# A change to a kernel

A Trainium2 kernel in raw Bass. Each change is traced through the code before it is run; then its result is given, and at the end why.

## The inputs

From the reference program:

~~~python
D_MODEL = 1024
BATCH = 1
SEQ = 256
DEPTH = 2
N_NSA_HEADS = 8
N_NSA_KV = 2
NSA_GROUP = N_NSA_HEADS // N_NSA_KV
N_SB_HEADS = 4
N_FOX_HEADS = 4
HEAD_DIM = D_MODEL // (N_NSA_HEADS + N_SB_HEADS + N_FOX_HEADS)
MIX_WIDTH = (N_NSA_HEADS + N_SB_HEADS + N_FOX_HEADS) * HEAD_DIM
ROPE_DIM = HEAD_DIM // 4
ROPE_THETA = 500000.0
CMP_BLOCK = 32
CMP_STRIDE = 16
CMP_HIDDEN = HEAD_DIM
SEL_BLOCK = 64
SEL_TOPK = 16
WINDOW = 512
Q_BLOCK = 128
SEL_Q_BLOCK = 32
MEM_LEN = 256
N_MEM_HEADS = 4
MEM_HEAD_DIM = 64
D_FF = 2816
CONV_WIDTH = 3
EPS = 1e-6
NSA_Q = N_NSA_HEADS * HEAD_DIM
NSA_KV = N_NSA_KV * HEAD_DIM
NSA_GATES = 3 * N_NSA_HEADS
SB_W = N_SB_HEADS * HEAD_DIM
FOX_W = N_FOX_HEADS * HEAD_DIM
IN_COLS = NSA_Q + 6 * NSA_KV + NSA_GATES + 3 * SB_W + 3 * FOX_W + N_FOX_HEADS
GRID_W = 64
CTX_LEN = 256
N_MIXERS = 2
RET_HEADS = 4
RET_QK_DIM = D_MODEL // RET_HEADS
RET_V_DIM = 2 * D_MODEL // RET_HEADS
RET_CHUNK = 128
DECAY_EXP_FWD = 5.0
DECAY_EXP_BWD = 5.5
def setup_inputs(seed=0):
    out = dict(first_inputs(seed))
    for name, value in second_inputs(seed + 1).items():
        if name != "x":
            out[name + "_2"] = value
    return out
def setup_inputs(seed=0):
    import zlib
    import numpy as np
    out = dict(_drawn_inputs(seed))
    spreads = {}
    factors = {'norm_mix': 3.144,
     'b_forget': 3.522,
     'cmp_pe_k': 8.0,
     'norm_cross': 8.0,
     'norm_mem': 8.0,
     'conv_b': 4.748,
     'norm_mix_2': 3.9,
     'norm_ffn_2': 6.535,
     'final_norm_2': 2.715}
    for name, (base, spread) in spreads.items():
        noise = np.random.default_rng([zlib.crc32(name.encode()), seed]).standard_normal(out[name].shape)
        drawn = base * np.exp(spread * noise) if base else spread * noise
        out[name] = __import__('jax').numpy.asarray(drawn.astype(out[name].dtype))
    for name, factor in factors.items():
        out[name] = (out[name] * factor).astype(out[name].dtype)
    return out
~~~

## The kernel

This version passes the check below. Parts that the changes do not touch are left out, as marked.

~~~python
import numpy as np
from contextlib import ExitStack
import concourse.bass as bass
from concourse import mybir
S = 256
D = 1024
KB = D // 128
DEPTH = 2
DH = 64
D_FF = 2816
FB = D_FF // 128
NC_BLK = 16
# ... lines 13 to 56 left out
V_CW = _take(DEPTH * 2 * FB * 3)
# ... lines 58 to 131 left out
class Chain:
    def __init__(self, eng, sem):
        self.eng, self.sem, self.n, self.i, self.per = eng, sem, 0, None, 0
    def value(self):
        return self.n if self.i is None else self.i * self.per + self.n
    def link(self, ins):
        ins.then_inc(self.sem, 1)
        self.n += 1
        self.eng.wait_ge(self.sem, self.value())
# ... lines 141 to 145 left out
def transformer(nc, xT_d, memT_d, ctxT_d, cond_d, stream_d, vecs_d, const_d, rope1_d, rope2_d, decay_d,
                gw_d, w1_d, w2_d, out_d):
# ... lines 148 to 150 left out
    with ctx:
        def sb(name, shape, dt=F32):
            return ctx.enter_context(nc.sbuf_tensor(name, shape, dt))
        def sem(name):
            return ctx.enter_context(nc.semaphore(name))
# ... lines 156 to 162 left out
        scr2 = sb("scr2", [128, 4, S])
        rms = sb("rms", [128, S])
        rstd = sb("rstd", [128, S])
        rstd_m = sb("rstd_m", [128, S])
# ... lines 167 to 172 stand in the diff
        gw = sb("gw", [128, KB, 28])
        gwh = sb("gwh", [128, KB, 28], F32R)
        gwl = sb("gwl", [128, KB, 28], F32R)
        gates = sb("gates", [128, 2, 24])
# ... lines 177 to 181 left out
        w2 = sb("w2", [64, 2, DH])
# ... lines 183 to 228 left out
        acc = [ctx.enter_context(nc.psum_tensor(f"acc{i}", [128, 512], F32)) for i in range(4)]
        proj = [ctx.enter_context(nc.psum_tensor(f"proj{i}", [128, 512], F32)) for i in range(2)]
        ob = [ctx.enter_context(nc.psum_tensor(f"ob{i}", [128, 512], F32)) for i in range(2)]
        misc = ob[1]
# ... lines 233 to 236 left out
        in_x, in_x2, in_mem, in_vec, in_ones, in_const, in_ctx = (
            sem(n) for n in ("in_x", "in_x2", "in_mem", "in_vec", "in_ones", "in_const", "in_ctx"))
        in_rope1, in_rope2, in_gw, in_w1v, in_w1k, in_w2 = (
            sem(n) for n in ("in_rope1", "in_rope2", "in_gw", "in_w1v", "in_w1k", "in_w2"))
        in_decay = [sem("in_decay0"), sem("in_decay1")]
        arrived = [sem(f"arrived{r}") for r in range(RING)]
        loaded = sem("loaded")
        consumed = sem("consumed")
        wh_ready = sem("wh_ready")
        mm_done = sem("mm_done")
        bank_free = [sem("bank_free0"), sem("bank_free1")]
        sq_ready, sq_used, rms_ready = sem("sq_ready"), sem("sq_used"), sem("rms_ready")
        t_ready, nh_ready, nl_ready = sem("t_ready"), sem("nh_ready"), sem("nl_ready")
        x_ready = sem("x_ready")
        a_chain, v_chain, p_chain = sem("a_chain"), sem("v_chain"), sem("p_chain")
        setup_a, setup_v, setup_p = sem("setup_a"), sem("setup_v"), sem("setup_p")
        gwh_ready, gwl_ready, gate_mm, gates_ready, fa_ready, fl_ready, fw_ready, cc_mm, cc_ready = (
            sem(n) for n in ("gwh_ready", "gwl_ready", "gate_mm", "gates_ready", "fa_ready", "fl_ready", "fw_ready", "cc_mm", "cc_ready"))
        rope_mm, cos_done, rope_done = sem("rope_mm"), sem("cos_done"), sem("rope_done")
        turn_mm, turned = sem("turn_mm"), sem("turned")
        kb_ready, part_mm, part_ready, hid_mm, hid_ready, cmp_mm, kc_ready, vc_ready, zero_ready = (
            sem(n) for n in ("kb_ready", "part_mm", "part_ready", "hid_mm", "hid_ready", "cmp_mm", "kc_ready", "vc_ready", "zero_ready"))
        cs_mm, cs_ready, ce_ready, pc_ready, pct_mm, pct_ready = (
            sem(n) for n in ("cs_mm", "cs_ready", "ce_ready", "pc_ready", "pct_mm", "pct_ready"))
        sc_ready, max_ready, exp_ready, p_ready, t_mm, pt_ready, pv_done = (
            sem(n) for n in ("sc_ready", "max_ready", "exp_ready", "p_ready", "t_mm", "pt_ready", "pv_done"))
        ln_ready, sp_ready, cut_ready = (sem(n) for n in ("ln_ready", "sp_ready", "cut_ready"))
        oh_ready, ol_ready = sem("oh_ready"), sem("ol_ready")
        tap_ready, silu_ready, prod_ready, fh_ready, fl2_ready = (
            sem(n) for n in ("tap_ready", "silu_ready", "prod_ready", "fh_ready", "fl2_ready"))
        in_cond, mod_ready, ret_sc, ret_w, ret_o, ret_sq, ret_ms, ret_rms, ret_t, ret_h, ret_l = (
# ... lines 268 to 273 stand in the diff
            for j in range(4):
                for g in range(2):
                    for branch in (1, 2):
                        out.append(dict(kind="soft", b=j, g=g, q=P[64 * g:64 * g + 64, j, :],
                                        k=P[64 * g:64 * g + 64, 8 + branch, :], v=2 * (branch - 1),
# ... lines 279 to 285 left out
        def units_memory():
            return finish([dict(kind="full", b=h // 2, g=h % 2, q=mq[64 * (h % 2):64 * (h % 2) + 64, h // 2, :],
                                k=mk[64 * (h % 2):64 * (h % 2) + 64, h // 2, :], v=2 * (h // 2), gate=None, first=True)
                           for h in range(4)])
        def finish(units):
            for n, u in enumerate(units):
                u["ends"] = n + 1 == len(units) or units[n + 1]["b"] != u["b"]
                u["starts"] = n == 0 or units[n - 1]["b"] != u["b"]
            return units
        def count(units, kinds):
            return sum(u["kind"] in kinds for u in units)
# ... lines 297 to 302 left out
        def loop(eng, steps, step, chain=None, per=0, peel=False):
# ... lines 304 to 314 left out
        def _(sp):
# ... lines 316 to 350 left out
        def _(act):
# ... lines 352 to 354 left out
            def split(r, s):
                act.wait_ge(loaded, r + 1)
                A(WH[:, s, :], ring[:, r % RING, :], ACT.Copy).then_inc(wh_ready, 1)
            def weights(k, evac=None, per=0, peel=False, before=None, tail=None, after=None):
                st = TABLE[k]
                def step(i, last):
                    for s in range(2):
# ... lines 362 to 364 left out
                        if before:
                            before(i, s)
# ... lines 367 to 380 left out
            def upper(step, count):
                act.wait_ge(prod_ready, count)
                A(FH[:, step, :], prod[:], ACT.Copy).then_inc(fh_ready, 1)
            def copy_to(dst, scale=1.0):
                def evac(i, s):
                    A(dst(i * 2 + s), proj[s][:, 0:S], ACT.Copy, scale=scale).then_inc(bank_free[s], 1)
# ... lines 387 to 423 left out
            def x_is(count):
                act.wait_ge(x_ready, count)
            def attend(units):
                u0, U = n["u"], len(units)
                def exps(v):
                    u, un = u0 + v, units[v]
                    if un["kind"] == "stick":
                        act.wait_ge(sc_ready, u + 1)
                        act.wait_ge(t_mm, u - 1)
                        p = scr1[:, 2 * (u % 2):2 * (u % 2) + 2, :].rearrange("p a n -> p (a n)")[:, 0:384]
                        chain.link(A(p, acc[u % 2][:, 0:384], ACT.Abs))
                        chain.link(A(p, p, ACT.Exp, scale=-1.0))
                        A(p, p, ACT.Ln, bias=1.0).then_inc(ln_ready, 1)
                        n["stick"] += 1
                        return
                    act.wait_ge(max_ready, n["soft"] + 1)
                    if u >= 2:
                        act.wait_ge(t_mm, u - 1)
                    for qt, (c, w) in enumerate(((0, 256), (256, 256)) if un["kind"] == "full" else ((0, 128), (128, 256))):
                        ins = A(scr1[:, 2 * (u % 2):2 * (u % 2) + 2, :].rearrange("p a n -> p (a n)")[:, c:c + w],
                                acc[u % 2][:, c:c + w], ACT.Exp, bias=nmax[:, u % 2, qt:qt + 1],
                                accum_out=sums[:, u % 2, qt:qt + 1])
                    ins.then_inc(exp_ready, 1)
                    n["soft"] += 1
                def turned_copy(v):
                    u, un = u0 + v, units[v]
                    act.wait_ge(t_mm, u + 1)
                    if u >= 2:
                        act.wait_ge(pv_done, u - 1)
                    w = 512 if un["kind"] == "full" else 384
                    dst = scr2[:, 2 * (u % 2):2 * (u % 2) + 2, :].rearrange("p a n -> p (a n)")[:, 0:w]
                    if un["kind"] == "stick":
                        A(dst, acc[u % 2][:, 0:w], ACT.Exp).then_inc(pt_ready, 1)
                    else:
                        A(dst, acc[2 + u % 2][:, 0:w], ACT.Copy).then_inc(pt_ready, 1)
                def out_block(v):
                    act.wait_ge(pv_done, u0 + v + 1)
                    A(AH[:, units[v]["b"], 0, :], ob[n["o"] % 2][:, 0:S], ACT.Copy).then_inc(oh_ready, 1)
                    n["o"] += 1
                exps(0)
                for v in range(U):
                    if v + 1 < U:
                        exps(v + 1)
                    turned_copy(v)
                    if v and units[v - 1]["ends"]:
                        out_block(v - 1)
                out_block(U - 1)
                n["u"] += U
# ... lines 472 to 477 stand in the diff
                        square(x, 0, kb)
                    act.wait_ge(in_x2, 16)
# ... lines 480 to 498 stand in the diff
                    A(mqkb[:], const[:, C_MQK:C_MQK + 128], ACT.Copy)
                    A(mkqb[:], const[:, C_MKQ:C_MKQ + 128], ACT.Copy)
                def memory_squares(step):
                    if step == 0:
                        act.wait_ge(in_mem, 16)
# ... lines 504 to 509 stand in the diff
                        for kb in (2 * step - 4, 2 * step - 3):
                            high(n["split"], kb, sel=1)
                weights(k0, copy_to(lambda j: P[:, j, :], DH ** -0.5), after=memory_squares if i == 0 else None)
                weights(k0 + 1, copy_to(lambda j: P[:, 8 + j, :]), after=memory_high)
                n["split"] += 1
                def mem_kv(step, s):
                    A((mk if step == 0 else mq)[:, s, :], proj[s][:, 0:S], ACT.Copy).then_inc(bank_free[s], 1)
# ... lines 517 to 526 left out
                for t, (dst, bank) in enumerate(((Vt[:, 0:4, :], proj[0]), (Vt[:, 4:8, :], proj[1]), (Vt[:, 8:12, :], ob[0]),
                                                 (Vm[:], acc[0]))):
                    act.wait_ge(turn_mm, 4 * i + t + 1)
                    A(dst, bank[:].rearrange("p (a n) -> p a n", a=4), ACT.Copy).then_inc(turned, 1)
# ... lines 531 to 536 left out
                A(CC[:], misc[:, 0:S], ACT.Copy).then_inc(cc_ready, 1)
# ... lines 538 to 543 left out
                A(csum[:, 0, :], proj[0][:, 0:DH], ACT.Copy).then_inc(part_ready, 1)
                act.wait_ge(part_mm, 2 * i + 2)
                A(csum[:, 1, :], proj[1][:, 0:DH], ACT.Copy).then_inc(part_ready, 1)
                act.wait_ge(hid_mm, 2 * i + 1)
                A(hidv[:], acc[0][0:64, 0:2 * NC_BLK].rearrange("p (g n) -> p g n", g=2).unsqueeze(2).to_broadcast([64, 2, 8, NC_BLK]),
                  ACT.Silu).then_inc(hid_ready, 1)
                act.wait_ge(hid_mm, 2 * i + 2)
                A(hidk[:], acc[1][0:64, 0:2 * NC_BLK].rearrange("p (g n) -> p g n", g=2), ACT.Silu).then_inc(hid_ready, 1)
                act.preload_act_table_set("natural_log_exp_and_others")
                act.wait_ge(cmp_mm, 2 * i + 2)
                A(kcmp[:], misc[:, 0:NC_BLK], ACT.Copy).then_inc(kc_ready, 1)
# ... lines 555 to 557 left out
                A(PcT[:], proj[1][:, 0:S], ACT.Copy).then_inc(pct_ready, 1)
                attend(units_first())
# ... lines 560 to 563 left out
                attend(units_memory())
# ... lines 565 to 567 left out
                def up(step, s):
# ... lines 569 to 572 left out
                    w2 = vecs[:, bass.ds(V_CW + i * 2 * FB * 3 + 2 * 2 * FB + j, 1)]
# ... lines 574 to 576 left out
                    A(cv[:, s, :], proj[s][:, 0:S], ACT.Identity, bias=cb, scale=w2).then_inc(tap_ready, 1)
# ... lines 578 to 584 left out
                weights(k0 + 6, up_upper, peel=True, before=up)
# ... lines 586 to 590 left out
            def second_ffn(k, layer, first):
                norm(x, shift=mod_of(layer, 3), squared=True)
                q = n["q"] + 1
                def swiglu(step, s):
                    if s == 0:
                        A(cv[:, 0, :], proj[0][:, 0:S], ACT.Silu).then_inc(bank_free[0], 1)
                    else:
                        act.wait_ge(bank_free[1], step + (q + 1))
                        A(FH[:, step, :], prod[:], ACT.Copy).then_inc(fh_ready, 1)
# ... lines 600 to 613 left out
            def gate(i, s):
                A(G2[:, i * 2 + s, :], proj[s][:, 0:S], ACT.Silu).then_inc(bank_free[s], 1)
            act.preload_act_table(ACT.Silu)
            weights(K + 1, gate)
            def keys(i, s):
                A(K2[:, i * 2 + s, :], proj[s][:], ACT.Copy, scale=256 ** -0.5).then_inc(bank_free[s], 1)
            weights(K + 2, keys)
            def values(i, s):
                act.wait_ge(turn_mm, i * 2 + (4 * DEPTH + s - 1))
                A(scr1[:, 2 * s:2 * s + 2, :].rearrange("p a n -> p (a n)"), proj[s][:], ACT.Copy).then_inc(bank_free[s], 1)
# ... lines 624 to 626 left out
            for h in range(RET_HEADS):
# ... lines 628 to 631 left out
                o = ob if h % 2 == 0 else proj
# ... lines 633 to 636 left out
                A(rms[:], acc[2][:, 0:S], ACT.Sqrt, bias=eps, scale=1.0 / 512).then_inc(ret_rms, 1)
                act.wait_ge(ret_t, h + 1)
                A(AH[:, 2 * h:2 * h + 2, :, :].rearrange("p a b n -> p (a b) n"), G2[:, 4 * h:4 * h + 4, :], ACT.Copy).then_inc(ret_h, 1)
# ... lines 640 to 645 left out
            def conv_in(i, s):
                if s == 0:
                    act.wait_ge(bank_free[1], i + (q + 1))
                    A(cv[:, 0, :], proj[0][:, 0:S], ACT.Copy).then_inc(bank_free[0], 1)
# ... lines 650 to 652 left out
            def conv_gate(i, s):
                A(cv[:, s, :], CU[:, i * 2 + s, 1:S + 1], ACT.Copy,
                  scale=vecs[:, bass.ds(i * 2 + (V_CW2 + KB + s), 1)]).then_inc(tap_ready, 1)
            def conv_upper(i, s):
                act.wait_ge(bank_free[s], i + (q2 + 2))
                A(FH[:, i * 2 + s, :], prod[:], ACT.Copy).then_inc(fh_ready, 1)
            weights(K + 8, conv_upper, before=conv_gate)
# ... lines 660 to 664 left out
        def _(dve):
            V = nc.vector
            chain = Chain(dve, v_chain)
            n = dict(norm=0, split=0, q=0, u=0, soft=0, stick=0, o=0, tap=0, pair=0, gated=0, x=0, bank=0)
            def split(r, p, s):
                dve.wait_ge(wh_ready, p + 1)
                V.tensor_tensor(WL[:, s, :], ring[:, r % RING, :], WH[:, s, :].bitcast(F32), ALU.subtract).then_inc(consumed, 1)
# ... lines 672 to 680 left out
            def residual(gate):
                for b in range(4):
                    n["bank"] += 1
                    dve.wait_ge(bank_done, n["bank"])
                    if gate is None:
                        V.tensor_tensor(x[:, 2 * b:2 * b + 2, :], x[:, 2 * b:2 * b + 2, :],
                                        acc[b][:].rearrange("p (a n) -> p a n", a=2), ALU.add).then_inc(x_ready, 1)
                        n["x"] += 1
                        continue
                    for kb in (2 * b, 2 * b + 1):
                        V.scalar_tensor_tensor(out=x[:, kb, :], in0=acc[b][:, kb % 2 * S:kb % 2 * S + S], scalar=gate[:, kb:kb + 1],
# ... lines 692 to 694 left out
            def weights(k, evac=None, per=0, peel=False, before=None, gate=None, into_x=False, after=None):
                st = TABLE[k]
                def part(i, last):
# ... lines 698 to 702 left out
                    for s in range(2):
                        if last and s == 1 and into_x:
                            residual(gate)
                        if before:
                            dve.wait_ge(mm_done, i * 2 + (st["p0"] + s + 1))
                            before(i, s)
# ... lines 709 to 712 left out
                        if evac:
                            if not before:
# ... lines 715 to 739 left out
            def lower(step, count):
                dve.wait_ge(fh_ready, count)
                V.tensor_tensor(FL[:, step, :], prod[:], FH[:, step, :].bitcast(F32), ALU.subtract).then_inc(fl2_ready, 1)
# ... lines 743 to 751 left out
            def low(m, kb, sel=0, shift=None):
                dve.wait_ge(nh_ready, 8 * m + kb + 1)
                hi = AH[:, kb, sel, :].bitcast(F32)
                if shift is None:
                    V.tensor_tensor(AL[:, kb, sel, :], scr2[:, kb % 4, :], hi, ALU.subtract).then_inc(nl_ready, 1)
                else:
                    V.scalar_tensor_tensor(out=AL[:, kb, sel, :], in0=scr2[:, kb % 4, :], scalar=shift[:, kb:kb + 1],
                                           in1=hi, op0=ALU.add, op1=ALU.subtract).then_inc(nl_ready, 1)
# ... lines 760 to 774 left out
            def attend(units):
                u0, U = n["u"], len(units)
# ... lines 777 to 779 left out
                def first(v):
                    u, un = u0 + v, units[v]
# ... lines 782 to 784 left out
                    for qt, (c, w) in enumerate(((0, 256), (256, 256)) if un["kind"] == "full" else ((0, 128), (128, 256))):
                        ins = V.tensor_reduce(nmax[:, u % 2, qt:qt + 1], acc[u % 2][:, c:c + w], AX.X, ALU.max, negate=True)
                    ins.then_inc(max_ready, 1)
                def second(v):
                    u, un = u0 + v, units[v]
                    if un["kind"] == "stick":
                        dve.wait_ge(ln_ready, n["stick"] + 1)
                        V.scalar_tensor_tensor(out=prob(u)[:, 0:384], in0=acc[u % 2][:, 0:384], scalar=0.0, in1=prob(u)[:, 0:384],
# ... lines 793 to 806 left out
                def out_block(v):
                    dve.wait_ge(oh_ready, n["o"] + 1)
                    b = units[v]["b"]
                    V.tensor_tensor(AL[:, b, 0, :], ob[n["o"] % 2][:, 0:S], AH[:, b, 0, :].bitcast(F32), ALU.subtract).then_inc(ol_ready, 1)
                    n["o"] += 1
                first(0)
                for v in range(U):
# ... lines 814 to 816 left out
                    if v >= 2 and units[v - 2]["ends"]:
                        out_block(v - 2)
                for v in (U - 2, U - 1):
                    if units[v]["ends"]:
# ... lines 821 to 826 left out
            for i in range(DEPTH):
                k0 = i * len(FIRST)
                if i == 0:
                    dve.wait_ge(in_vec, 16)
                    split(0, 0, 0)
                    dve.wait_ge(in_x, 16)
                    dve.wait_ge(in_x2, 16)
# ... lines 834 to 844 stand in the diff
                        for kb in (2 * step - 6, 2 * step - 5):
                            low(m, kb, sel=1)
                    if 1 <= step <= 4:
                        for kb in (2 * step - 2, 2 * step - 1):
                            scaled(m, memT, vecs[:, V_MEM + i * KB:V_MEM + (i + 1) * KB], kb, rstd_m)
# ... lines 850 to 859 left out
                chain.link(V.scalar_tensor_tensor(out=fw[:, :, 32:36], in0=fu[:], scalar=0.0, in1=fl[:], op0=ALU.min, op1=ALU.subtract))
                V.tensor_scalar(fw[:, :, 0:4], fw[:, :, 32:36], -1.0, None, ALU.mult).then_inc(fw_ready, 1)
                for part, (b0, nb, banks) in enumerate(((0, 4, (0, 1)), (8, 3, (2, 3)))):
                    dve.wait_ge(rope_mm, 2 * i + part + 1)
                    for c, bank in enumerate(banks):
                        w = min(2, nb - 2 * c)
                        V.tensor_tensor(scr1[:, 2 * c:2 * c + w, :], acc[bank][:, 0:w * S].rearrange("p (a n) -> p a n", a=w),
# ... lines 867 to 873 left out
                V.tensor_tensor(VCb[:].rearrange("p j (g e) -> p j g e", g=2),
                                ob[0][:, 0:128].rearrange("p (g e) -> p g e", g=2).unsqueeze(1).to_broadcast([128, 4, 2, 64]),
# ... lines 876 to 878 left out
                for g in range(2):
                    chain.link(V.tensor_tensor(cs[:, :, 4 * g:4 * g + 4, :],
                                               proj[g][:, 0:128].rearrange("p (t h n) -> p t h n", t=2, h=4),
# ... lines 882 to 885 left out
                V.tensor_tensor(cs[:], cs[:], cmx[:].unsqueeze(3).to_broadcast([128, 2, 8, NC_BLK]), ALU.subtract).then_inc(cs_ready, 1)
# ... lines 887 to 892 left out
                attend(units_first())
# ... lines 894 to 897 left out
                attend(units_memory())
# ... lines 899 to 902 left out
                def up(step, s):
# ... lines 904 to 906 left out
                    chain.link(V.scalar_tensor_tensor(out=cv[:, s, 1:S], in0=proj[s][:, 0:S - 1], scalar=vecs[:, bass.ds(j + (cw + 2 * FB), 1)],
                                                      in1=cv[:, s, 1:S], op0=ALU.mult, op1=ALU.add))
                    V.scalar_tensor_tensor(out=cv[:, s, 2:S], in0=proj[s][:, 0:S - 2], scalar=vecs[:, bass.ds(j + cw, 1)],
# ... lines 910 to 919 left out
                weights(k0 + 6, up_lower, per=2, peel=True, before=up)
# ... lines 921 to 943 left out
            def second_ffn(k, layer):
# ... lines 945 to 947 left out
                def product(step, s):
# ... lines 949 to 952 left out
                    V.tensor_tensor(prod[:], cv[:, 0, :], proj[1][:, 0:S], ALU.mult).then_inc(bank_free[1], 1)
# ... lines 954 to 956 left out
                weights(k, swiglu, before=product)
# ... lines 958 to 967 left out
            def turned_out(i, s, m):
                dve.wait_ge(turn_mm, m)
                V.tensor_copy(V2[:, :, bass.ds(i * 256 + s * 128, 128)], acc[s][:].rearrange("p (a n) -> p a n", a=4)).then_inc(turned_v, 1)
# ... lines 971 to 987 left out
            for what in (Q2, K2):
                for h in range(RET_HEADS):
                    dve.wait_ge(rope_mm, 2 * DEPTH + rot + 1)
                    sc = scr2[:, 2 * (rot % 2):2 * (rot % 2) + 2, :]
                    chain.link(V.tensor_tensor(sc, acc[2 + rot % 2][:].rearrange("p (a n) -> p a n", a=2),
# ... lines 993 to 997 left out
            def decayed(h):
# ... lines 999 to 1002 left out
                for b in range(2):
                    V.tensor_tensor(scr1[:, 2 * b:2 * b + 2, :].rearrange("p a n -> p (a n)"), acc[b][:],
                                    D2[:, h % 2, 512 * b:512 * b + 512], ALU.mult).then_inc(ret_w, 1)
            decayed(0)
            for h in range(RET_HEADS):
                o = ob if h % 2 == 0 else proj
# ... lines 1009 to 1020 left out
                V.tensor_tensor(AL[:, 2 * h:2 * h + 2, :, :].rearrange("p a b n -> p (a b) n"), g4, hi.bitcast(F32),
                                ALU.subtract).then_inc(ret_l, 1)
# ... lines 1023 to 1029 left out
            def conv_in(i, s):
                if s == 1:
                    dve.wait_ge(bank_free[0], i + (q + 2))
                    V.tensor_tensor(CU[:, i, 1:S + 1], cv[:, 0, :], proj[1][:, 0:S], ALU.mult).then_inc(bank_free[1], 1)
# ... lines 1034 to 1036 left out
            def conv_gate(i, s):
# ... lines 1038 to 1042 left out
                V.tensor_tensor(prod[:], cv[:, s, :], proj[s][:, 0:S], ALU.mult).then_inc(bank_free[s], 1)
            def conv_lower(i, s):
                dve.wait_ge(fh_ready, i * 2 + (n["gated"] + s + 1))
                V.tensor_tensor(FL[:, i * 2 + s, :], prod[:], FH[:, i * 2 + s, :].bitcast(F32), ALU.subtract).then_inc(fl2_ready, 1)
                dve.wait_ge(fl2_ready, i * 2 + (n["gated"] + s + 1))
            weights(K + 8, conv_lower, per=4, before=conv_gate)
            n["gated"] += 8
            weights(K + 9, gate=mod_of(1, 2), into_x=True)
            second_ffn(K + 10, 1)
            norm(x, vecs[:, V_FINAL:V_FINAL + KB], final=(ybuf, y_ready))
# ... lines 1053 to 1058 stand in the diff
                if i:
                    pool.wait_ge(mm_done, TABLE[i * len(FIRST)]["p0"])
                G.memset(rows_k[:], 0.0).then_inc(zero_ready, 1)
                pool.wait_ge(nl_ready, 8 * (4 * i + 2))
                G.memset(scr2[:], 0.0).then_inc(zero_ready, 1)
                pool.wait_ge(zero_ready, 2 * i + 2)
                def compressed_rows(which, blk, out):
                    pe0 = V_PE + (2 * i + which) * CMP_L
                    for g in range(2):
                        own = slice(64 * g, 64 * g + 64)
                        src = P[own, blk, :].rearrange("p (n r) -> p r n", r=16)
                        for half in range(2):
                            ins = G.tensor_tensor(out[own, 16 * half:16 * half + 16, NC_BLK * g:NC_BLK * g + N_CMP], src[:, :, half:half + N_CMP],
# ... lines 1072 to 1074 left out
                    pool.wait_ge(kb_ready, 8 * i + (4 if which else 8))
# ... lines 1076 to 1078 left out
                for part, (b0, nb) in enumerate(((0, 4), (8, 3))):
                    pool.wait_ge(rope_mm, 2 * i + part + 1)
                    G.tensor_tensor(P[:, b0:b0 + nb, :], P[:, b0:b0 + nb, :],
# ... lines 1082 to 1084 left out
                u0 = i * (len(units_first()) + len(units_memory()))
                for v, un in enumerate(units_first()):
                    if un["kind"] == "stick":
# ... lines 1088 to 1091 left out
                        G.affine_select(out=d, in_=d, pattern=[[0, 2], [1, 128]], compare_op=ALU.is_gt, fill=0.0,
# ... lines 1093 to 1096 left out
            for what in (Q2, K2):
                for h in range(RET_HEADS):
                    pool.wait_ge(rope_mm, 2 * DEPTH + rot + 1)
                    G.tensor_tensor(what[:, 2 * h:2 * h + 2, 0:S], what[:, 2 * h:2 * h + 2, 0:S],
# ... lines 1101 to 1103 left out
            G.memset(CU[:, :, 0:1], 0.0).then_inc(p_chain, 1)
            G.memset(CU[:, :, S + 1:S + 2], 0.0).then_inc(p_chain, 1)
            pool.wait_ge(p_chain, links + 2)
            pool.sem_inc(setup_p, 1)
        @block.tensor
        def _(pe):
            T = nc.tensor
# ... lines 1111 to 1116 stand in the diff
                return WL[:, s, 128 * t:128 * t + 128]
            def sum_squares(kb):
                pe.wait_ge(sq_ready, 8 * n["norm"] + kb + 1)
                mm(misc[:, 0:S], ones, scr1[:, kb % 4, :], kb == 0, kb == KB - 1).then_inc(sq_used, 1)
            def norm(split=True):
# ... lines 1122 to 1127 stand in the diff
                q = n["q"] + 1
                normed = 8 * (n["split"] - 1)
                def step(i):
                    for s in range(2):
                        pe.wait_ge(wh_ready, i * 2 + (st["p0"] + s + 1))
                        pe.wait_ge(bank_free[s], i + q)
                        for kb in range(KB):
                            mm(proj[s][:, 0:w], upper(s, kb), hi(kb), kb == 0, False)
                            mm(proj[s][:, 0:w], upper(s, kb), lo(kb), False, False)
                        pe.wait_ge(consumed, piece_place(st, i, s) + 1)
                        for kb in range(KB):
                            ins = mm(proj[s][:, 0:w], lower(s, kb), hi(kb), False, kb == KB - 1)
                        ins.then_inc(mm_done, 1)
                def first_step():
# ... lines 1142 to 1144 left out
                    for kb in range(KB):
                        pe.wait_ge(nh_ready, normed + kb + 1)
                        for s in range(2):
                            mm(proj[s][:, 0:w], upper(s, kb), hi(kb), kb == 0, False)
                        pe.wait_ge(nl_ready, normed + kb + 1)
                        for s in range(2):
                            mm(proj[s][:, 0:w], upper(s, kb), lo(kb), False, False)
                    for s in range(2):
                        pe.wait_ge(consumed, piece_place(st, 0, s) + 1)
                        for kb in range(KB):
                            ins = mm(proj[s][:, 0:w], lower(s, kb), hi(kb), False, kb == KB - 1)
# ... lines 1156 to 1170 left out
            def add(k, hi, lo, after_first=None):
                st = TABLE[k]
                def half(t):
                    return acc[t // 2][:, t % 2 * S:t % 2 * S + S]
# ... lines 1175 to 1184 left out
                def last_step(i, first):
# ... lines 1186 to 1201 left out
                    pe.wait_ge(bank_done, n["bank"] + 4)
                    pe.sem_inc(mm_done, 1)
                    n["bank"] += 4
# ... lines 1205 to 1210 left out
                    with pe.Fori(1, st["steps"] - 1) as i:
                        step(i, False)
                    last_step(st["steps"] - 1, False)
            def add_gated(k, done, blocks):
                pe.wait_ge(fl2_ready, done + 2)
                add(k, lambda s0, s: FH[:, s0 * 2 + s, :], lambda s0, s: FL[:, s0 * 2 + s, :],
                    after_first=lambda: pe.wait_ge(fl2_ready, done + blocks))
            def attend(units, before=None):
                u0, U = n["u"], len(units)
                softs = [n["soft"] + sum(w["kind"] != "stick" for w in units[:v + 1]) for v in range(U)]
                def flat(buf, u):
                    return buf[:, 2 * (u % 2):2 * (u % 2) + 2, :].rearrange("p a n -> p (a n)")
                def scores(v):
                    u, un = u0 + v, units[v]
                    bank = acc[u % 2]
                    if v >= 2:
                        if units[v - 2]["kind"] == "stick":
# ... lines 1228 to 1231 left out
                    if un["kind"] == "stick":
                        mm(bank[:, 0:256], k[:, 0:128], q, True, False)
                        mm(bank[:, 256:384], k[:, 128:256], q[:, 128:256], False, False).then_inc(sc_ready, 1)
                        return
                    for qt, (c, w) in enumerate(((0, 256), (256, 256)) if un["kind"] == "full" else ((0, 128), (128, 256))):
                        ins = mm(bank[:, c:c + w], q[:, 128 * qt:128 * qt + 128], k[:, 0:w], True, un["kind"] == "full")
                        if un["kind"] == "fox":
                            h = un["h"]
                            mm(bank[:, c:c + w], const[:, C_ID + h:C_ID + h + 1].to_broadcast([128, 128]), CC[:, 0:w], False, False)
                            mm(bank[:, c:c + w], CC[:, 128 * qt:128 * qt + 128],
                               const[:, C_ID + 32 + h:C_ID + 33 + h].to_broadcast([128, w]), False, False)
                        if un["kind"] != "full":
                            ins = mm(bank[:, c + w - 128:c + w], identb[:], mqkb[:], False, True)
                    ins.then_inc(sc_ready, 1)
                def turn(v):
                    u, un = u0 + v, units[v]
                    if un["kind"] == "stick":
                        pe.wait_ge(cut_ready, sum(w["kind"] == "stick" for w in units[:v + 1]) + n["stick"])
                        sp = flat(scr1, u)
                        mm(acc[u % 2][:, 0:256], const[:, C_NTRI:C_NTRI + 128], sp[:, 0:256], False, False)
                        mm(acc[u % 2][:, 128:256], const[:, C_NONE:C_NONE + 128], sp[:, 256:384], False, False)
                        mm(acc[u % 2][:, 256:384], const[:, C_NTRI:C_NTRI + 128], sp[:, 256:384], False, False)
                        mm(acc[u % 2][:, 0:128], identb[:], mkqb[:], False, False)
                        mm(acc[u % 2][:, 256:384], identb[:], mkqb[:], False, True).then_inc(t_mm, 1)
# ... lines 1256 to 1260 left out
                    for src, dst in blocks:
                        ins = T.transpose(acc[2 + u % 2][:, dst:dst + 128], flat(scr1, u)[:, src:src + 128], ident)
                    ins.then_inc(t_mm, 1)
                def values(v):
                    u, un = u0 + v, units[v]
                    bank = ob[(n["o"]) % 2]
                    if un["starts"]:
                        if n["o"] >= 2:
                            pe.wait_ge(ol_ready, n["o"] - 1)
                        if before:
                            before(un, bank)
# ... lines 1272 to 1275 left out
                    mm(bank[g:g + 64, 0:256], vt[:, un["v"], g:g + 64], pt[:, 0:256], un["first"], False)
                    if un["kind"] == "full":
                        ins = mm(bank[g:g + 64, 0:256], vt[:, un["v"] + 1, g:g + 64], pt[:, 256:512], False, True)
                    else:
                        ins = mm(bank[g:g + 64, 128:256], vt[:, un["v"] + 1, g:g + 64], pt[:, 256:384], False, True)
                    ins.then_inc(pv_done, 1)
                    if un["ends"]:
                        n["o"] += 1
                scores(0)
                scores(1)
                for v in range(U):
                    turn(v)
                    if v + 2 < U:
                        scores(v + 2)
                    values(v)
                n["u"] += U
# ... lines 1292 to 1297 stand in the diff
            XM = lambda buf: (lambda kb: buf[:, kb, :, :].rearrange("p a n -> p (a n)"))
            for i in range(DEPTH):
                k0 = i * len(FIRST)
                norm()
                def memory_sums(step):
# ... lines 1303 to 1315 left out
                pe.wait_ge(gwl_ready, i + 1)
                if i == 0:
                    pe.wait_ge(in_const, 16)
                for t in range(2):
                    for kb in range(KB):
                        a, b = AH[:, kb, 0, 128 * t:128 * t + 128], AL[:, kb, 0, 128 * t:128 * t + 128]
                        dst = misc[:, 28 * t:28 * t + 28]
                        mm(dst, a, gwh[:, kb, :], kb == 0, False)
                        mm(dst, a, gwl[:, kb, :], False, False)
                        ins = mm(dst, b, gwh[:, kb, :], False, kb == KB - 1)
# ... lines 1326 to 1328 left out
                for t, bank in enumerate((proj[0], proj[1], ob[0], acc[0])):
                    for c in range(4):
                        blk = 4 * t + c
                        src = mq[:, c // 2, 128 * (c % 2):128 * (c % 2) + 128] if t == 3 else \
                            P[:, 16 + blk // 2, 128 * (blk % 2):128 * (blk % 2) + 128]
                        ins = T.transpose(bank[:, 128 * c:128 * c + 128], src, ident)
                    ins.then_inc(turn_mm, 1)
                pe.wait_ge(turned, 4 * i + 4)
                for part, blocks in enumerate((((0, 0), (1, 0), (2, 1), (3, 1)), ((8, 2), (9, 2), (10, 3)))):
# ... lines 1338 to 1343 stand in the diff
                mm(misc[:, 128:256], fw[:, 0, :], ones, True, False)
                mm(misc[:, 128:256], fw[:, 1, :], tri, False, True).then_inc(cc_mm, 1)
                def partial_sums(turn, rows, weights, bank):
                    pe.wait_ge(in_w1k if turn else in_w1v, 32 * (i + 1))
                    pe.wait_ge(kb_ready, 8 * i + 4 * (turn + 1))
                    for l in range(CMP_L):
                        t = 32 * (l % 4)
                        ins = mm(bank[t:t + 32, 0:DH], rows[:, l, :], weights[:, l, :], l < 4, l >= CMP_L - 4)
                    ins.then_inc(part_mm, 1)
                def hidden(turn, bank):
# ... lines 1354 to 1359 stand in the diff
                hidden(1, acc[1])
                pe.wait_ge(in_w2, 32 * (i + 1))
                pe.wait_ge(hid_ready, 2 * i + 1)
                for g in range(2):
                    ins = mm(ob[0][:, 64 * g:64 * g + 64], hidv[:, g, :, :].rearrange("p h n -> p (h n)"), w2[:, 1, :], True, True)
# ... lines 1365 to 1367 left out
                for g in range(2):
                    ins = mm(misc[64 * g:64 * g + 64, 0:NC_BLK], w2[:, 0, :], hidk[:, g, :], True, True)
                ins.then_inc(cmp_mm, 1)
                pe.wait_ge(kc_ready, i + 1)
                pe.wait_ge(rope_done, 2 * i + 1)
                for t in range(2):
                    for h in range(8):
                        g, j = h // 4, h % 4
# ... lines 1376 to 1381 stand in the diff
                ins.then_inc(pct_mm, 1)
                def compressed(un, bank):
                    if un["b"] < 4:
                        pe.wait_ge(pct_ready, i + 1)
                        pe.wait_ge(vc_ready, i + 1)
                        mm(bank[:, 0:S], VCb[:, un["b"], :], PcT[:], True, False)
                attend(units_first(), compressed)
                pe.wait_ge(ol_ready, n["o"] - KB + 2)
                add(k0 + 3, lambda s0, s: AH[:, s0 * 2 + s, 0, :], lambda s0, s: AL[:, s0 * 2 + s, 0, :],
                    after_first=lambda: pe.wait_ge(ol_ready, n["o"]))
                norm()
                make(k0 + 4, X(AH), X(AL), fresh=True)
                pe.wait_ge(bank_free[0], n["q"] + 1)
                pe.wait_ge(bank_free[1], n["q"] + 1)
                attend(units_memory())
                pe.wait_ge(ol_ready, n["o"])
                add(k0 + 5, lambda s0, s: AH[:, s0 * 2 + s, 0, :], lambda s0, s: AL[:, s0 * 2 + s, 0, :])
                norm()
                make(k0 + 6, X(AH), X(AL), fresh=True)
                add_gated(k0 + 7, FB * i, FB)
            K = DEPTH * len(FIRST)
            def second_ffn(k, gated):
# ... lines 1404 to 1412 left out
            def turn_values(s, m):
                if m is not None:
                    pe.wait_ge(turned_v, m)
                for c in range(4):
                    src = scr1[:, 2 * s + c // 2, 128 * (c % 2):128 * (c % 2) + 128]
                    ins = T.transpose(acc[s][:, 128 * c:128 * c + 128], src, ident)
# ... lines 1419 to 1421 left out
            def values_step(i, first):
                for s in range(2):
                    pe.wait_ge(wh_ready, i * 2 + (st["p0"] + s + 1))
                    pe.wait_ge(bank_free[s], i + q)
                    for kb in range(KB):
                        mm(proj[s][:], upper(s, kb), XM(AH)(kb), kb == 0, False)
                        mm(proj[s][:], upper(s, kb), XM(AL)(kb), False, False)
                    pe.wait_ge(consumed, piece_place(st, i, s) + 1)
                    for kb in range(KB):
                        ins = mm(proj[s][:], lower(s, kb), XM(AH)(kb), False, kb == KB - 1)
# ... lines 1432 to 1436 left out
            with pe.Fori(2, 8) as i:
                for s in range(2):
                    pe.wait_ge(wh_ready, i * 2 + (st["p0"] + s + 1))
                    pe.wait_ge(bank_free[s], i + q)
                    for kb in range(KB):
                        mm(proj[s][:], upper(s, kb), XM(AH)(kb), kb == 0, False)
                        mm(proj[s][:], upper(s, kb), XM(AL)(kb), False, False)
                    pe.wait_ge(consumed, piece_place(st, i, s) + 1)
                    for kb in range(KB):
                        ins = mm(proj[s][:], lower(s, kb), XM(AH)(kb), False, kb == KB - 1)
# ... lines 1447 to 1454 left out
            for what in (Q2, K2):
                for h in range(RET_HEADS):
                    if rot >= 2:
                        pe.wait_ge(rope_done, 2 * DEPTH + rot - 1)
                    for c in range(2):
                        ins = mm(acc[2 + rot % 2][:, c * S:c * S + S], rope2[:, 0:128], what[:, 2 * h + c, 0:S], True, True)
# ... lines 1461 to 1464 left out
            def ret_scores(h):
                if h:
                    pe.wait_ge(ret_w, 2 * h)
                for jt in range(4):
                    for c in range(2):
                        ins = mm(acc[jt // 2][:, jt % 2 * S:jt % 2 * S + S], K2[:, 2 * h + c, 128 * jt:128 * jt + 128], Q2[:, 2 * h + c, :],
                                 c == 0 and jt % 2 == 0, c == 1)
                ins.then_inc(ret_sc, 1)
            def ret_norm(h):
                for b in range(4):
# ... lines 1475 to 1477 left out
                    ins = mm(acc[2][:, 0:S], ones, scr2[:, b, :], b == 0, b == 3)
                ins.then_inc(ret_ms, 1)
            ret_scores(0)
            for h in range(RET_HEADS):
                o = ob if h % 2 == 0 else proj
# ... lines 1483 to 1514 left out
def layout(inp):
# ... lines 1516 to 1551 left out
        for step in range(st["steps"]):
# ... lines 1553 to 1564 left out
    for i in range(DEPTH):
        for which, name in ((0, "cmp_pe_k"), (1, "cmp_pe_v")):
            at = V_PE + (2 * i + which) * CMP_L
# ... lines 1568 to 1571 left out
    gw = np.stack([np.concatenate([a["w_in"][i][:, 1280:1304], a["w_in"][i][:, f0:]], 1).reshape(KB, 128, 28).transpose(1, 0, 2)
                   for i in range(DEPTH)])
    w1 = np.stack([np.stack([a[n_][i].transpose(1, 0, 2) for n_ in ("cmp_wk1", "cmp_wv1")]) for i in range(DEPTH)])
    w2 = np.stack([np.stack([a[n_][i] for n_ in ("cmp_wk2", "cmp_wv2")]) for i in range(DEPTH)])
    return dict(xT=features_first(a["x"][0]), memT=features_first(a["mem"][0]), ctxT=features_first(a["ctx_2"][0]),
                cond=np.ascontiguousarray(np.stack([a["c_2"][0], a["c_ctx_2"]])), stream=stream, vecs=v, const=constants(), rope1=rope_first(), rope2=rope_second(), decay=decays().reshape(RET_HEADS, 128, 4 * S),
                gw=np.ascontiguousarray(gw), w1=np.ascontiguousarray(w1), w2=np.ascontiguousarray(w2))
# ... lines 1579 to 1589 left out
~~~

## The check

Each version is built for the chip and then run in the instruction-level simulator with its race detector on. The run must end, and the outputs must be finite and agree with the reference within bounds. A version can fail by a data race, a semaphore race, a deadlock, NaN or inf, wrong values, a read of memory that it has not written, or a refusal by the build. The simulator fills memory that was never written with NaN and refuses most reads of bytes that still belong to an earlier tile.

## Change 1, to the kernel above

~~~diff
--- before.py
+++ after.py
@@ -167,6 +167,7 @@
         rms_m = rms
         vecs = sb("vecs", [128, NV])
         const = sb("const", [128, NCONST])
+        still = sb("still", [128, 512], BF16)
         identb = sb("identb", [128, 128], BF16)
         mqkb = sb("mqkb", [128, 128], BF16)
         mkqb = sb("mkqb", [128, 128], BF16)
@@ -268,6 +269,7 @@
             sem(n) for n in ("in_cond", "mod_ready", "ret_sc", "ret_w", "ret_o", "ret_sq", "ret_ms", "ret_rms", "ret_t", "ret_h", "ret_l"))
         y_ready, out_done, turned_v = sem("y_ready"), sem("out_done"), sem("turned_v")
         bank_done = sem("bank_done")
+        still_ready = sem("still_ready")
         block = ctx.enter_context(nc.Block())
         def units_first():
             out = []
@@ -472,6 +474,10 @@
             act.preload_act_table(ACT.Sqrt)
             for i in range(DEPTH):
                 k0 = i * len(FIRST)
+                def small_weights():
+                    act.dma_start(gw[:], gw_d[i]).then_inc(in_gw, 16)
+                    for which in range(2):
+                        act.dma_start(w2[:, which, :], w2_d[i, which]).then_inc(in_w2, 16)
                 if i == 0:
                     act.wait_ge(in_x, 16)
                     for kb in range(4):
@@ -480,19 +486,16 @@
                     for kb in range(4, KB):
                         square(x, 0, kb)
                     norm(x, squared=True, between=lambda s: split(s, s))
+                    small_weights()
                     act.dma_start(crow[:], cond_d[0:1, :].to_broadcast([128, PIECE])).then_inc(in_cond, 16)
                     act.dma_start(crow_ctx[:], cond_d[1:2, :].to_broadcast([128, PIECE])).then_inc(in_cond, 16)
                 else:
+                    small_weights()
                     norm(x, squared=True)
-                act.dma_start(gw[:], gw_d[i]).then_inc(in_gw, 16)
-                for which in range(2):
-                    act.dma_start(w2[:, which, :], w2_d[i, which]).then_inc(in_w2, 16)
                 act.wait_ge(mm_done, TABLE[k0]["p0"])
                 for which, dst, arrival in ((1, W1v, in_w1v), (0, W1k, in_w1k)):
                     for g in range(2):
                         act.dma_start(dst[64 * g:64 * g + 64, :, :], w1_d[i, which]).then_inc(arrival, 16)
-                act.wait_ge(in_gw, 16 * (i + 1))
-                A(gwh[:], gw[:], ACT.Copy).then_inc(gwh_ready, 1)
                 if i == 0:
                     act.wait_ge(in_const, 16)
                     A(identb[:], ident, ACT.Copy)
@@ -504,6 +507,9 @@
                     for kb in (2 * step, 2 * step + 1):
                         square(memT, n["norm"], kb)
                 def memory_high(step):
+                    if step == 0:
+                        act.wait_ge(in_gw, 16 * (i + 1))
+                        A(gwh[:], gw[:], ACT.Copy).then_inc(gwh_ready, 1)
                     if step == 1 and i == 0:
                         root(rms_m)
                     if 2 <= step <= 5:
@@ -834,11 +840,12 @@
                 norm(x, vecs[:, V_MIX + i * KB:V_MIX + (i + 1) * KB])
                 if i == 0:
                     split(1, 1, 1)
-                dve.wait_ge(gwh_ready, i + 1)
-                V.tensor_tensor(gwl[:], gw[:], gwh[:].bitcast(F32), ALU.subtract).then_inc(gwl_ready, 1)
                 weights(k0)
                 def memory_norm(step):
                     m = n["split"]
+                    if step == 5:
+                        dve.wait_ge(gwh_ready, i + 1)
+                        V.tensor_tensor(gwl[:], gw[:], gwh[:].bitcast(F32), ALU.subtract).then_inc(gwl_ready, 1)
                     if step == 1 and i == 0:
                         root(rstd_m)
                     if step >= 3:
@@ -1053,6 +1060,7 @@
         @block.gpsimd
         def _(pool):
             G = nc.gpsimd
+            G.memset(still[:], 0.0).then_inc(still_ready, 1)
             links = 0
             stick = 0
             for i in range(DEPTH):
@@ -1111,6 +1119,9 @@
             n = dict(norm=0, split=0, q=0, u=0, soft=0, o=0, bank=0)
             def mm(out, lhsT, rhs, start, stop):
                 return T.matmul(out, lhsT, rhs, start=start, stop=stop, skip_group_check=True)
+            def turn_over(count, bank=ob[0]):
+                for _ in range(count):
+                    mm(bank[:], still[:, 0:128], still[:], True, True)
             def upper(s, t):
                 return WH[:, s, 128 * t:128 * t + 128]
             def lower(s, t):
@@ -1122,6 +1133,7 @@
                 n["split"] += split
                 for kb in range(KB):
                     sum_squares(kb)
+                turn_over(14)
                 n["norm"] += 1
             def make(k, hi, lo, w=S, fresh=False, after=None):
                 st = TABLE[k]
@@ -1292,6 +1304,8 @@
                 n["soft"] = softs[-1]
                 n["stick"] += sum(w["kind"] == "stick" for w in units)
             n["stick"] = 0
+            pe.wait_ge(still_ready, 1)
+            turn_over(16)
             pe.wait_ge(in_ones, 16)
             X = lambda buf: (lambda kb: buf[:, kb, 0, :])
             M = lambda buf: (lambda kb: buf[:, kb, 1, :])
@@ -1338,6 +1352,7 @@
                     for c, (blk, bank) in enumerate(blocks):
                         ins = mm(acc[bank][:, c % 2 * S:c % 2 * S + S], const[:, C_ROT:C_ROT + 128], P[:, blk, :], True, True)
                     ins.then_inc(rope_mm, 1)
+                turn_over(14, proj[1])
                 pe.wait_ge(fw_ready, i + 1)
                 tri = const[:, C_TRI:C_TRI + 128]
                 mm(misc[:, 0:128], fw[:, 0, :], tri, True, True)
@@ -1354,6 +1369,7 @@
                     pe.wait_ge(part_ready, 2 * i + turn + 1)
                     mm(bank[0:64, 0:2 * NC_BLK], csum[:, turn, :], const[:, C_SUM4:C_SUM4 + 2 * NC_BLK], True, True).then_inc(hid_mm, 1)
                 partial_sums(0, rows_v, W1v, proj[0])
+                turn_over(14, proj[1])
                 partial_sums(1, rows_k, W1k, proj[1])
                 pe.wait_ge(rope_done, 2 * i + 2)
                 hidden(0, acc[0])
@@ -1376,6 +1392,7 @@
                         ins = mm(proj[g][:, (t * 4 + j) * NC_BLK:(t * 4 + j + 1) * NC_BLK],
                                  P[64 * g:64 * g + 64, j, 128 * t:128 * t + 128], kcmp[64 * g:64 * g + 64, :], True, True)
                 ins.then_inc(cs_mm, 1)
+                turn_over(14)
                 pe.wait_ge(pc_ready, i + 1)
                 for t in range(2):
                     ins = T.transpose(proj[1][:, 128 * t:128 * t + 128], cs[:, t, :, :].rearrange("p h n -> p (h n)"), ident)
~~~

### Trace

1. Hunks in order.
   - 1: new SBUF tensor `still` [128,512] BF16, 1 KiB per partition.
   - 2: new semaphore `still_ready`.
   - 3 and 4: the ACT DMAs into `gw` and `w2` become `small_weights()`, issued before `norm` for i=1 and after it for i=0. The `gwh` copy leaves this place.
   - 5: the `gwh` copy goes to step 0 of `memory_high`.
   - 6: the DVE `gwl` subtract goes to step 5 of `memory_norm`.
   - 7: Pool memsets `still`.
   - 8: PE helper `turn_over` writes all 512 columns of a bank, default `ob[0]`.
   - 9: 14 such matmuls in each `norm`.
   - 10: PE waits `still_ready`, then 16 into `ob[0]`.
   - 11 and 12: 14 each into `proj[1]`, after the rope matmuls and after `partial_sums(0, ...)`.
   - 13: 14 into `ob[0]` after `cs_mm`.

2. Does `still` have its bytes before the first read? `G.memset(still[:], 0.0).then_inc(still_ready, 1)` is the first Pool instruction and covers all 512 columns. PE executes `pe.wait_ge(still_ready, 1)` before `turn_over(16)`, and nothing rewrites it. Operands are SBUF BF16, the stationary is 128 columns and the moving 512. The fp32 output is 512 x 4 = 2048 bytes, exactly one bank. This is legal and initialized.

3. Can the earlier DMA into `gw` or `w2` overwrite layer 0 data still in use? For i=1 the previous readers are ACT (`gwh` copy), DVE (`gwl` subtract) and PE (`w2` matmuls). Layer 0's later ACT work runs through `attend`, which waits `pv_done`, and through the FFN, where `upper` waits `prod_ready`. PE reaches those `pv_done` values after the `w2` matmuls, and DVE reaches its products after the `gwl` subtract. These waits precede layer 1 in ACT's program, so the moved DMA is ordered after the old readers. The counts also fit: `in_gw` gains 16 per layer and ACT waits 16*(i+1); `in_w2` gains 32 and PE waits 32*(i+1).

4. Could the moved `gwh`/`gwl` pair deadlock? ACT issues `gwh` at step 0 of the k0+1 pass, incrementing `gwh_ready` to i+1. DVE waits that value at step 5. The pass produces blocks copied to `P[:, 8 + j, :]`, and the later transposes read blocks 16 to 21, so j runs to 13, which is 7 steps; step 5 exists. PE waits `gwl_ready` only in the gate section, after that projection. The value chain is acyclic on the printed lines. The `after` call inside `weights` is left out, but the same hook already accepts numeric tests such as `step == 1` and `2 <= step <= 5`.

5. Does `turn_over(14)` in `norm` strike a live `ob[0]`? At the first norm nothing has used the bank except PE's own warm-up. The norm after k0+3 follows `after_first=lambda: pe.wait_ge(ol_ready, n["o"])`. DVE increments `ol_ready` on the read of `ob`, and it had waited `oh_ready` from ACT's read, so both readers have finished. The norm after k0+5 follows `pe.wait_ge(ol_ready, n["o"])`, and layer 1's first norm inherits these. `misc` is `ob[1]`, so the sum-of-squares result awaiting ACT is in another bank. Those printed norms close; the parts around the later norms are left out.

6. Do the `proj[1]` bursts collide? The first comes after `pe.wait_ge(turned, 4 * i + 4)`, so ACT has copied the transposed values out of `proj[1]`. The second comes after `partial_sums(0, rows_v, W1v, proj[0])`; its result sits in `proj[0]`. The next writer of `proj[1]` is `partial_sums(1, ...)`, whose first matmul in each quadrant has `start` true, so zeros and written bits left behind do no harm. Both are clean.

7. Now hunk 13. Who last wrote `ob[0]`, and who reads it? For i=0, PE runs `mm(ob[0][:, 64 * g:64 * g + 64], hidv..., True, True)` for g=0,1, filling columns 0 to 127. DVE reads them: `V.tensor_tensor(VCb[:]..., ob[0][:, 0:128]...`. The completion is published as `vc_ready`, which PE awaits in `compressed` at `pe.wait_ge(vc_ready, i + 1)`.

8. PE's path to the burst: after the `ob[0]` matmuls come the two `misc` matmuls with `cmp_mm`, `pe.wait_ge(kc_ready, 1)`, `pe.wait_ge(rope_done, 1)`, 16 score matmuls into `proj`, `cs_mm`, then 14 matmuls over all of `ob[0]`. Is DVE's `VCb` read ordered before these by some wait? `kc_ready` is ACT's copy `A(kcmp[:], misc[:, 0:NC_BLK], ...)`, which waits only `cmp_mm` and does not involve DVE's read. `rope_done` 1 concerns the rope writes, and PE already awaited value 2 before `hidden(0, ...)`, prior even to the `ob[0]` matmuls. So neither carries the read.

9. Do later waits help? `pe.wait_ge(pc_ready, i + 1)` would imply DVE's progress past `VCb`, as DVE reads the scores after it, but it stands after the burst. `vc_ready` is later still, inside `attend`. Before the change the next `ob[0]` write was `mm(bank[:, 0:S], VCb..., PcT..., True, False)`, behind `vc_ready`; the burst moves a write ahead of it. Lines 1365 to 1367 are left out, but they precede `cmp_mm` 2 and the printed `vc_ready` wait is the one in `compressed`.

10. The consequence: PE writes zeros in columns 0 to 127 of `ob[0]` while DVE may be reading them, over all four quadrants. The Trainium skill on PSUM says that TensorE writing and VectorE reading the same bank and quadrant at once raises a collision and gives wrong read data. A slow DVE would also read zeros for the compressed values. A fast DVE merely escapes in time; no semaphore orders the pair.

11. Weighing: steps 2 to 6 close on named waits. Step 8 leaves a PSUM read by DVE and a PE overwrite unordered in both layers, and the race detector judges ordering rather than luck. Wrong values would need DVE to lose in time, and the race is met first either way. The forecast is a data race on `ob[0]` at the burst after `cs_mm`.

Verdict before the run: it fails with a data race (chance of passing: 10 in 100).

### Result

The version failed with a data race.

~~~text
PsumBankConflict: PSUM bank conflict (core 0): PE WRITE(ob0) and the earlier DVE READ(ob0) both use PSUM bank 6, partitions 0-31, and nothing orders them: the earlier instruction is DVE instruction #75 and engine PE is only synchronized with DVE instructions through #74.
Prior Instruction I-2936 : DVE TensorTensor wait:S[cmp_mm]>=1 out=[dt.float32@VCb_56_set:[[512, 128], [1, 512]]] in=[dt.float32@ob0_set:[[512, 128], [0, 4], [1, 128]], dt.float32@const_set+1057:[[1097, 128], [1, 8], [0, 64]]] op=AluOpType.mult  update:S[vc_ready]++1
Current Instruction I-6793 :  PE Matmult out=[dt.float32@ob0_set:[[512, 128], [1, 512]]] in=[dt.bfloat16@still_set:[[512, 128], [1, 512]], dt.bfloat16@still_set:[[512, 128], [1, 128]]] start_tensor_calc=True stop_tensor_calc=True tile_size=(128, 128) tile_position=(0, 0) 
~~~

## Trying a fix

Step 8 found this fault: I-2936 is DVE's `VCb` read of `ob0`, instruction #75, publishing `vc_ready`; I-6793 is the burst after `cs_mm`, with PE synchronized only through #74. Waiting for `vc_ready` before that burst supplies the missing edge and keeps the burst.

~~~diff
--- before.py
+++ after.py
@@ -1393,4 +1393,5 @@
                                  P[64 * g:64 * g + 64, j, 128 * t:128 * t + 128], kcmp[64 * g:64 * g + 64, :], True, True)
                 ins.then_inc(cs_mm, 1)
+                pe.wait_ge(vc_ready, i + 1)
                 turn_over(14)
                 pe.wait_ge(pc_ready, i + 1)
~~~

DVE raises `vc_ready` once per layer on the read itself, so `i + 1` orders that read before the burst in both layers. That read waits only for `cmp_mm`, already signalled, so no cycle appears; `cs_mm` is also raised first. No space or count changes. The remaining risk is a hidden conflict at a `turn_over(14)` inside the later norms around retention, where the waits are left out; the printed norms close. Chance of passing: 86 in 100.

The patched version passed the check.

The run confirms that the wait orders DVE's read before the burst in both layers, and the later norms raised no hidden conflict in the simulator; the patched version was not run on a chip. It cures the fault with the one missing edge and keeps all the bursts. It gives up the overlap of this burst with that read. A bank with no reader left would keep the overlap, once its readers are checked.

## Why change 1 failed

A PE write needs a wait that covers the last access by another engine, read or write, to each bank and quadrant that it writes. Before the change, the wait in `compressed` gave that order to the next printed write of `ob[0]`. The rule comes from the message, and the Trainium skill's PSUM page supports it: a TensorE write and a VectorE read in one bank and quadrant at once collide, and the read returns wrong data. A chip is exposed whenever the burst starts before DVE's read has ended: an overlap collides, and a read that comes after the burst finds zeros. How often either would happen is not run.

The trace in hindsight. The forecast was right. Steps 7 to 10 decided it and hold: neither `kc_ready` nor `rope_done` carries DVE's read of `ob[0]`. The message settles the doubt in step 9 about the unseen lines.

Recounted: 512 x 4 = 2048 bytes fills one bank; `in_gw` gains 16 and `in_w2` 32 per layer; blocks 8 to 21 are 14, so 7 steps, and step 5 exists.

Step 4 rested on the left-out call of `after`, and step 5 left parts around later norms open. The patched version keeps the bursts of step 5 and the moved pair of step 4, so in the simulator both raise nothing.

To carry over. When filler matmuls are added into a PSUM bank, find the last access by each other engine to the quadrants they write, and check that a PE wait that covers it, directly or through other waits, stands before the filler, not after it.
